# A change to a kernel

A Trainium2 kernel in raw Bass. Each change is traced through the code before it is run; then its result is given, and at the end why.

## The inputs

From the reference program:

~~~python
D_MODEL = 1024
BATCH = 1
SEQ = 2048
DEPTH = 1
HEAD_DIM = 64
ATTN_GROUPS = ((128, 1), (512, 4), (2048, 16))
N_ATTN_GROUPS = len(ATTN_GROUPS)
HEADS_PER_GROUP = 8
N_ATTN_HEADS = N_ATTN_GROUPS * HEADS_PER_GROUP
ATTN_OUT_WIDTH = HEADS_PER_GROUP * HEAD_DIM
QKV_WIDTH = 3 * N_ATTN_HEADS * HEAD_DIM
BLOCK = 128
REL_BUCKETS = 32
REL_MAX_DIST = 2048
SSM_WIDTH = D_MODEL // 2
SSM_GROUP = 16
SSM_GROUPS = SSM_WIDTH // SSM_GROUP
SSM_STATE = 64
IN_WIDTH = QKV_WIDTH + SSM_WIDTH + 2 * D_MODEL
N_EXPERTS = 32
TOP_K = 4
D_FF = D_MODEL
SWIGLU_LIMIT = 7.0
SWIGLU_ALPHA = 1.702
EPS = 1e-6
kernel_name = "hybrid_dilated_attn_s5_moe_block"
~~~

The reference program's inputs, by name, type and shape:

~~~text
x: float32 [1, 2048, 1024]
g_mix: float32 [1, 1024]
w_in: float32 [1, 1024, 7168]
q_gain: float32 [1, 3, 64]
k_gain: float32 [1, 3, 64]
rel_bias: float32 [32, 24]
ssm_a_re: float32 [1, 32, 64]
ssm_a_im: float32 [1, 32, 64]
ssm_log_dt: float32 [1, 32]
ssm_b_re: float32 [1, 32, 64, 16]
ssm_b_im: float32 [1, 32, 64, 16]
ssm_c_re: float32 [1, 32, 16, 64]
ssm_c_im: float32 [1, 32, 16, 64]
ssm_d: float32 [1, 512]
w_glu: float32 [1, 512, 512]
b_glu: float32 [1, 512]
w_attn_proj: float32 [1, 512, 1024]
w_ssm_proj: float32 [1, 512, 1024]
w_out: float32 [1, 1024, 1024]
g_ffn: float32 [1, 1024]
w_router: float32 [1, 1024, 32]
b_router: float32 [1, 32]
w_gate_up: float32 [1, 32, 1024, 2048]
b_gate_up: float32 [1, 32, 2048]
w_down: float32 [1, 32, 1024, 1024]
b_down: float32 [1, 32, 1024]
~~~

## The kernel

This version passes the check below. Parts that the changes do not touch are left out, as marked.

~~~python
import math
from contextlib import ExitStack
import numpy as np
import concourse.bass as bass
from concourse import mybir
ALU = mybir.AluOpType
ACT = mybir.ActivationFunctionType
AX = mybir.AxisListType
F32 = mybir.dt.float32
F32R = mybir.dt.float32r
I32 = mybir.dt.int32
U32 = mybir.dt.uint32
ds = bass.ds
P = 128
D = 1024
KD = D // P
S = 2048
NT = S // P
DH = 64
GROUPS = ((128, 1), (512, 4), (2048, 16))
HG = 8
AW = HG * DH
NFT = AW // P
# ... lines 24 to 31 left out
RW = DH + 2
SW = 512
SG, SC, SN = 32, 16, 64
PAIRS = SG // 2
# ... lines 36 to 52 left out
class Tools:
# ... lines 54 to 57 left out
    def sb(self, name, shape, dt=F32):
        return self.ctx.enter_context(self.nc.sbuf_tensor(f"{self.tag}_{name}", list(shape), dt))
    def ps(self, name, shape=(P, 512), dt=F32):
        return self.ctx.enter_context(self.nc.psum_tensor(f"{self.tag}_{name}", list(shape), dt))
# ... lines 62 to 72 left out
    def sems(self, names):
        return [self.sem(n) for n in names.split()]
# ... lines 75 to 86 left out
def make_constants(nc, ident, upper, ones):
    with ExitStack() as ctx:
        t_ = Tools(nc, ctx, "cst")
        filled, made = t_.sems("filled made")
        with nc.Block() as block:
            @block.gpsimd
            def _(pool):
                pool.memset(ident[:, :], 0.0).then_inc(filled, 1)
# ... lines 95 to 97 left out
                pool.affine_select(out=ident[:, :], in_=ident[:, :], compare_op=ALU.not_equal, fill=1.0, base=0,
# ... lines 99 to 102 left out
def project(nc, x, g_row, w_in, ident, ssm, rel_bias, onehot, prm, rho, s5_d, rows_d, rep_d, u_d, qkv_d, gate_d,
# ... lines 104 to 114 left out
    BP = 4
# ... lines 116 to 149 left out
        bank = 4 + j % 2 if post == "c11" else j
# ... lines 151 to 182 left out
]
# ... lines 184 to 208 left out
    with ExitStack() as ctx:
        t_ = Tools(nc, ctx, "prj")
# ... lines 211 to 224 left out
        hss, hms, hrms, hrstd = (t_.sb(n, [P, 2, HG]) for n in ("hss", "hms", "hrms", "hrstd"))
        pt = [t_.ps(f"t{h}") for h in range(2)]
        po = [t_.ps(f"p{n}") for n in range(6)]
# ... lines 228 to 231 left out
        u_lead, map_lead = t_.sems("u_lead map_lead")
        (g_in, ss_ready, ms_ready, rms_ready, rstd_ready, h_ready, turned, high_ready, low_ready, wh_ready, wl_ready,
         w_free, mm, act_done, dve_done, gated, q_done, summed, sq_ready, hss_ready, hms_ready, hrms_ready,
         hrstd_ready) = t_.sems(
            "g_in ss_ready ms_ready rms_ready rstd_ready h_ready turned high_ready low_ready wh_ready wl_ready "
            "w_free mm act_done dve_done gated q_done summed sq_ready hss_ready hms_ready hrms_ready hrstd_ready")
        (sum_in, sum_step, sum_ready, sum_out, comb_ready, comb_out, a12_out, blk_step, blk_sum, blk_high,
         blk_ready) = t_.sems("sum_in sum_step sum_ready sum_out comb_ready comb_out a12_out blk_step blk_sum blk_high blk_ready")
        tab_out = [t_.sem(f"tab_out{z}") for z in range(2)]
        zeroed, pads_out = t_.sems("zeroed pads_out")
        (prm_in, dt_ready, step, decay_known, rho_ready, tab_ready, hot_in, negated, rows_mm, rows_saved,
         rows_out, rep_out) = t_.sems("prm_in dt_ready step decay_known rho_ready tab_ready hot_in negated rows_mm rows_saved "
                             "rows_out rep_out")
        cpad_out = [t_.sem(f"cpad_out{z}") for z in range(2)]
        (c_in, step_p, blocks_ready, cpad_ready, inm_ready, in_turned, first_mm, inT_saved, first_saved, inT_out,
         first_out, step_f) = t_.sems("c_in step_p blocks_ready cpad_ready inm_ready in_turned first_mm inT_saved first_saved inT_out "
# ... lines 248 to 260 left out
        rel = xt[0][0:BUCKETS + 1, 0:NG * HG]
        hot = [t[0:BUCKETS + 1, at:at + STEPS_W] for t, at in ((xt[0], 128), (xt[1], 0), (xt[1], 512))]
        rows = [t[0:HG, at:at + STEPS_W] for t, at in ((xt[2], 0), (xt[2], 512), (gb, 0))]
# ... lines 264 to 281 left out
        def splits_at(g):
            x, j = divmod(g, NJ)
# ... lines 284 to 291 left out
        with nc.Block() as block:
            @block.gpsimd
            def _(pool):
# ... lines 295 to 303 left out
                def row_sums(n):
                    xl, xu, z = xt
                    lo, hi = slice(0, AW), slice(AW, D)
# ... lines 307 to 357 left out
            def _(sp):
                def load_slice(s):
                    x, kk = divmod(s, KH)
# ... lines 361 to 371 left out
                def load_x(n):
# ... lines 373 to 376 left out
                    else:
                        pair, upper = divmod(n - 2 * NJ, 2)
# ... lines 379 to 387 left out
                def store_rows_of(n):
                    xl, xu, z = xt
                    lo, hi = slice(0, AW), slice(AW, D)
# ... lines 391 to 394 left out
                def store_row_sums(n):
                    xl, xu, z = xt
                    lo, hi = slice(0, AW), slice(AW, D)
# ... lines 398 to 449 left out
                def store_rows():
                    sp.wait_ge(rows_saved, NG)
                    for g in range(NG):
                        sp.dma_start(rows_d[g * HG:(g + 1) * HG, :], rows[g]).then_inc(rows_out, 16)
# ... lines 454 to 528 left out
            def _(pe):
                def turn(b):
                    pe.wait_ge(h_ready, b + 1)
                    for h in range(2):
                        if b:
                            pe.wait_ge(low_ready, 2 * (b - 1) + h + 1)
                        for k in range(4):
                            last = pe.transpose(pt[h][:, k * P:(k + 1) * P],
                                                xt[b % XR][:, (4 * h + k) * P:(4 * h + k + 1) * P], ident[:, :])
                        last.then_inc(turned, 1)
                def turn_block(i):
# ... lines 540 to 542 left out
                    for k in range(4):
                        last = pe.transpose(pt[i % 2][:, k * P:(k + 1) * P], src[:, k * P:(k + 1) * P], ident[:, :])
                    last.then_inc(turned, 1)
                def pair(p):
# ... lines 547 to 550 left out
                    for k in range(KT):
                        for r in range(2):
                            n = 2 * k + r
                            last = pe.transpose(pt[0][:, n * P:(n + 1) * P], inm[z][:, r, k * P:(k + 1) * P], ident[:, :])
# ... lines 555 to 564 left out
                for g in range(NSTEP):
                    x, j = divmod(g, NJ)
# ... lines 567 to 579 left out
                    for kk in range(KH):
# ... lines 581 to 586 left out
                        if mats[q][0] == GATE:
                            cols = slice(j * P, (j + 1) * P)
                            pairs = ((w[:, cols], h[:, kk, :]), (w[:, cols], l[:, kk, :]), (wlow[:, cols], h[:, kk, :]))
                        else:
                            toks = slice(j * P, (j + 1) * P)
                            pairs = ((h[:, kk, toks], w), (h[:, kk, toks], wlow), (l[:, kk, toks], w))
                        for n, (lhs, rhs) in enumerate(pairs):
                            last = pe.matmul(bank(g)[:, :], lhs, rhs, start=(start and kk == 0 and n == 0),
                                             stop=(kk == KH - 1 and n == 2), skip_group_check=True)
# ... lines 596 to 603 left out
                    if g == at(BIAS, 8):
                        pe.wait_ge(negated, 1)
                        pe.wait_ge(low_ready, NB1)
                        for n in range(NG):
                            if n == 2:
                                pe.wait_ge(rows_saved, 1)
                            pe.matmul(pt[n % 2][0:HG, 0:STEPS_W], rel[:, n * HG:(n + 1) * HG], hot[n], start=True,
                                      stop=True).then_inc(rows_mm, 1)
            @block.scalar
            def _(act):
# ... lines 614 to 626 left out
                def high(i):
# ... lines 628 to 633 left out
                def split(s):
                    act.wait_ge(raw_in[s % RAW], 16 * (s // RAW) + 16)
                    if s >= RING:
                        x, kk = divmod(s - RING, KH)
# ... lines 638 to 642 left out
                def sum_high(n):
                    o, kks = SUMMED[n // 2][0], slice(n % 2 * 2, n % 2 * 2 + 2)
# ... lines 645 to 707 left out
                high(0)
                high(1)
# ... lines 710 to 713 left out
                high(2)
                high(3)
                left = list(range(len(outs)))
                for g in range(NSTEP + 4):
# ... lines 718 to 720 left out
                    if g in TILE_AT:
                        b = TILE_AT[g]
                        high(2 * b)
                        high(2 * b + 1)
# ... lines 725 to 734 left out
                    if g in block_at:
                        high(block_at[g])
# ... lines 737 to 750 left out
            def _(dve):
                tt, tsc, stt = dve.tensor_tensor, dve.tensor_scalar, dve.scalar_tensor_tensor
                def mean(b):
                    z = slice(b % 2, b % 2 + 1)
# ... lines 755 to 761 left out
                def normalise(b):
                    z = slice(b % 2, b % 2 + 1)
# ... lines 764 to 770 left out
                def low(i):
                    half, o, j = blocks_[i]
                    part = (slice(None), slice(None), slice(j * P, (j + 1) * P))
# ... lines 774 to 789 left out
                def head_means(g):
                    if g in out_of and out_of[g] in q_no:
                        i = q_no[out_of[g]]
                        dve.wait_ge(sq_ready, i + 1)
                        dve.tensor_reduce(hss[:, i % 2, :], sq[:, :].rearrange("p (h d) -> p h d", h=HG), AX.X,
                                          ALU.add).then_inc(hss_ready, 1)
                        dve.wait_ge(hss_ready, i + 1)
                        tsc(hms[:, i % 2, :], hss[:, i % 2, :], 1.0 / DH, EPS, ALU.mult, ALU.add).then_inc(hms_ready, 1)
                def head_scales(g):
                    if g in out_of and out_of[g] in q_no:
# ... lines 800 to 804 left out
                        heads = ot[e % OR][:, :].rearrange("p (h d) -> p h d", h=HG)
                        tt(heads, heads, hrstd[:, i % 2, :].unsqueeze(2).to_broadcast([P, HG, DH]),
                           ALU.mult).then_inc(q_done, 1)
                go_blk = Steps(dve, blk_step)
                def sum_op(n):
                    o, x, y, op = SUMMED[n // 8]
                    part, what = ((0, 0), (0, 1), (0, 2), (1, 0), (1, 1), (1, 2), (0, 3), (1, 3))[n % 8]
                    kks = slice(part * 2, part * 2 + 2)
# ... lines 813 to 829 left out
                go = Steps(dve, step)
# ... lines 831 to 847 left out
                def maps():
                    t4 = vv[8:12]
                    one, two = slice(0, PAIRS), slice(PAIRS, 2 * PAIRS)
# ... lines 851 to 939 left out
                def table(b):
                    ct, sn = tabs[b % 2]
                    q = slice(b * BP, (b + 1) * BP)
# ... lines 943 to 961 left out
                def bias_rows():
                    for g in range(NG):
                        dve.wait_ge(rows_mm, g + 1)
                        dve.tensor_copy(rows[g], pt[g % 2][0:HG, 0:STEPS_W]).then_inc(rows_saved, 1)
                def blocks(p):
                    for h in range(2):
                        rows, cols = slice(SN * h, SN * (h + 1)), slice(SC * h, SC * (h + 1))
                        dve.tensor_copy(bblk[p % 2][rows, 0, cols], br[rows, p, :]).then_inc(blocks_ready, 1)
                        tsc(bblk[p % 2][rows, 1, cols], bi[rows, p, :], -1.0, None, ALU.mult).then_inc(blocks_ready, 1)
                def save_pair(p):
# ... lines 972 to 978 left out
                    tt(skip, ident[0:2 * SC, 0:SC], ident[0:2 * SC, SC:2 * SC], ALU.add)
# ... lines 980 to 997 left out
                low(0)
                low(1)
# ... lines 1000 to 1003 left out
                low(2)
                low(3)
                making_maps, making_tables = maps(), tables()
                for g in range(NSTEP + 3):
# ... lines 1008 to 1010 left out
                    if g in TILE_AT:
                        b = TILE_AT[g]
                        low(2 * b)
                        low(2 * b + 1)
# ... lines 1015 to 1021 left out
                    if g in block_at:
                        low(block_at[g])
# ... lines 1024 to 1044 left out
def s5(nc, u_d, ident, rho, s5_d, y_out, loads, early, rows0):
    tab_d, cpad_d, inT_d, first_d = s5_d
    BP = 4
    NB = PAIRS // BP
# ... lines 1049 to 1051 left out
    with ExitStack() as ctx:
        t_ = Tools(nc, ctx, "s5")
# ... lines 1054 to 1069 left out
        ps_t = t_.ps("t", (P, 4, P))
        ps_x = [t_.ps(f"x{z}", (P, 2, 2, NC)) for z in range(2)]
        ps_y = [t_.ps(f"y{z}", (P, 2, W)) for z in range(2)]
        ps_o = [t_.ps(f"o{z}", (P, 4, NC)) for z in range(2)]
        next_in, half_ordered = t_.sems("next_in half_ordered")
        tok_in = [None] + [t_.sem(f"tok_in{f}") for f in range(1, NB)]
        tab_in, map_in, cpad_in, f_in, y_stored = ([t_.sem(f"{n}{z}") for z in range(2)] for n in (
            "tab_in", "map_in", "cpad_in", "f_in", "y_stored"))
        (ordered, zeroed, u_turned, u8_ready, x_mm, x_saved, step_v, rotated, scanned, st_ready, y_mm, y_saved, o_turned,
         o_saved) = t_.sems(
            "ordered zeroed u_turned u8_ready x_mm x_saved step_v rotated scanned st_ready y_mm y_saved o_turned "
            "o_saved")
        with nc.Block() as block:
            @block.sync
            def _(sp):
                tokens = u_d.rearrange("(p j) c -> p j c", j=TS)
                def load_tok(f):
                    cols = slice(f * P, (f + 1) * P)
                    sp.dma_start(tok[:, :, cols], tokens[:, :, cols]).then_inc(tok_in[f], 16)
                def load_maps(b):
                    q = slice(b * BP, (b + 1) * BP)
# ... lines 1091 to 1104 left out
                def load_outputs(b):
                    q = slice(b * BP, (b + 1) * BP)
# ... lines 1107 to 1114 left out
                def store(b):
                    sp.wait_ge(o_saved, 4 * (b + 1))
# ... lines 1117 to 1124 left out
                for b in range(2, NB):
                    load_maps(b)
                for b in range(2, NB):
# ... lines 1128 to 1133 left out
                for b in range(NB):
                    store(b)
                sp.wait_ge(next_in, 16 * len(loads))
                for z in range(2):
                    sp.wait_ge(y_stored[z], 16 * NB // 2)
            @block.gpsimd
            def _(pool):
# ... lines 1141 to 1154 left out
                for b in range(1, NB):
                    order(b)
            @block.tensor
            def _(pe):
                def turn_inputs(p):
                    b, q = divmod(p, BP)
# ... lines 1161 to 1166 left out
                    for h in range(2):
                        for k in range(KT):
                            steps = ust[b % 2][:, 2 * q + h, k * JT:(k + 1) * JT, :]
                            last = pe.transpose(ps_t[:, 2 * h + k, :], steps.rearrange("p j c -> p (j c)"), ident[:, :])
                    last.then_inc(u_turned, 1)
                def chunk_states(p):
                    b, q = divmod(p, BP)
# ... lines 1174 to 1183 left out
                    for r in range(2):
                        for h in range(2):
                            rows = slice(SN * h, SN * (h + 1))
# ... lines 1187 to 1219 left out
                def turn_outputs(b):
                    pe.wait_ge(y_saved, BP * b + BP)
                    for n in range(4):
                        i = 4 * b + n
                        if i >= 2:
                            pe.wait_ge(o_saved, i - 1)
                        for j in range(4):
                            last = pe.transpose(ps_o[i % 2][:, j, :], tok[:, 4 * n + j, b * P:(b + 1) * P], ident[:, :])
# ... lines 1228 to 1230 left out
                for b in range(NB):
# ... lines 1232 to 1234 left out
                    if b + 2 < NB:
                        forward(b + 2)
                turn_outputs(NB - 1)
            @block.scalar
            def _(act):
                def save_inputs(p):
                    b, q = divmod(p, BP)
# ... lines 1242 to 1265 left out
                for b in range(NB):
                    save_outputs(b)
                    if b + 2 < NB:
                        forward(b + 2)
            @block.vector
            def _(dve):
                tt, stt = dve.tensor_tensor, dve.scalar_tensor_tensor
                go = Steps(dve, step_v)
                def scan(b):
                    z = b % 2
                    ct, sn = tab[z][:, 0, :, :], tab[z][:, 1, :, :]
                    q = slice(b * BP, (b + 1) * BP)
# ... lines 1278 to 1295 left out
                    go(tt(rt[3], re, sn, ALU.mult))
                    if b >= 2:
                        dve.wait_ge(y_mm, BP * (b - 1))
                    n = NC - 1
                    for h in range(2):
                        rows = slice(SN * h, SN * (h + 1))
                        tt(st[z][rows, h, 0, :, 1:], rt[0][rows, :, 0:n], rt[1][rows, :, 0:n], ALU.subtract)
                        last = stt(st[z][rows, h, 1, :, 1:], rt[2][rows, :, 0:n], -1.0, rt[3][rows, :, 0:n], ALU.mult,
                                   ALU.subtract)
                    go(last)
                    dve.sem_inc(st_ready, 1)
                def flat(t):
                    return t[:, :, :, :].rearrange("p r q n -> p (r q n)")
                def save_yT(b):
                    if b >= 2:
                        dve.wait_ge(y_stored[b % 2], 16 * (b // 2))
                    for n in range(4):
                        i = 4 * b + n
                        dve.wait_ge(o_turned, i + 1)
                        dve.tensor_copy(yT[b % 2][:, :].rearrange("p (n j) -> p j n", j=TS)[:, 4 * n:4 * n + 4, :],
                                        ps_o[i % 2][:, :, :]).then_inc(o_saved, 1)
                for b in range(2):
                    scan(b)
                for b in range(NB):
                    if b + 2 < NB:
                        scan(b + 2)
                    save_yT(b)
def bucket_onehot():
    hot = np.zeros((BUCKETS + 1, len(GROUPS), STEPS_W), np.float32)
    exact = BUCKETS // 2
    for g, (window, dilation) in enumerate(GROUPS):
        steps = 2 * P - 1 - np.arange(STEPS_W)
        inside = (steps >= 0) & (steps <= window // dilation)
        dist = np.clip(steps, 0, None) * dilation
        far = exact + (np.log(np.maximum(dist, 1).astype(np.float32) / exact) / np.log(MAX_DIST / exact)
                       * (BUCKETS - exact)).astype(np.int32)
        bucket = np.where(dist < exact, dist, np.minimum(far, BUCKETS - 1))
        hot[bucket[inside], g, np.nonzero(inside)[0]] = 1.0
        hot[BUCKETS, g] = np.where(inside, 0.0, MASKED)
    return hot
def shifted_bias(rep_d, g):
    return bass.AP(rep_d.tensor, rep_d.offset + g * HG * STEPS_W + P - 1,
                   [[len(GROUPS) * HG * STEPS_W - 1, P], [STEPS_W, HG], [1, 2 * P]])
def attention(nc, qkv_d, gains, rep_d, ident, pieces, spare, early, rows0, y_src, att_d):
    NB, PR = 6, 3
    AO = 4
    blocks = [(0, b * P, 1, b == 0) for b in range(NT)]
    blocks += [(1, b * 4 * P + r, 4, b == 0) for r in range(4) for b in range(NT // 4)]
    blocks += [(2, r, 16, True) for r in range(16)]
    NBL = len(blocks)
    PB = HG // 2
    NU = NBL * PB
    with ExitStack() as ctx:
        t_ = Tools(nc, ctx, "att")
        bias = [early[:, :].rearrange("p (h s) -> p h s", h=HG)]
        bias += [t_.sb(f"bias{g}", [P, HG, 2 * P]) for g in range(1, len(GROUPS))]
        blk = [rows0[:, :].rearrange("p (i n) -> p i n", i=3)]
        blk += [spare[:, r * 3 * AW:(r + 1) * 3 * AW].rearrange("p (i n) -> p i n", i=3) for r in range(NB - 1)]
        qz = [t_.sb(f"qz{z}", [P, HG, P]) for z in range(2)]
        kT = [t_.sb(f"kT{z}", [P, NFT, 2 * P]) for z in range(2)]
# ... lines 1356 to 1374 stand in the diff
            return n < NBL and not blocks[n][3]
        kept = [sum(goes_on(m + 1) for m in range(n)) for n in range(NBL + 1)]
        with nc.Block() as block:
            @block.sync
            def _(sp):
                def load(n):
                    g, row, step, _ = blocks[n]
                    if n >= NB:
                        sp.wait_ge(pv_mm, PB * (n - NB + 2))
                    sp.dma_start(blk[n % NB][:, :, :], qkv_d[g, row:row + (P - 1) * step + 1:step, :, :]).then_inc(
                        blk_in[n % NB], 16)
                def load_bias(g):
                    sp.dma_start(bias[g][:, :, :], shifted_bias(rep_d, g)).then_inc(bias_in[g], 16)
                for n in range(1, NB - 1):
                    load(n)
                for g in range(1, len(GROUPS)):
                    load_bias(g)
                for n in range(NBL):
                    if n + NB - 1 < NBL:
                        load(n + NB - 1)
                    if n % 2 == 0 and n // 2 < len(pieces):
                        r = n // 2
                        if r >= PR:
                            sp.wait_ge(low, r - PR + 1)
                        sp.dma_start(raw[r % PR][:, :], pieces[r][0]).then_inc(raw_in[r % PR], 16)
                    if n == NT + 1:
# ... lines 1401 to 1407 stand in the diff
                for z in range(AO):
                    sp.wait_ge(ao_out[z], 16 * len(range(z, NBL, AO)))
            @block.gpsimd
            def _(pool):
                for z in range(2):
                    pool.memset(qz[z][:, :, :], 0.0).then_inc(zeros, 1)
                t_.clear_used(pool)
                for n in range(NBL):
                    if goes_on(n + 1):
                        pool.wait_ge(k_ready, n + 1)
                        if n:
                            pool.wait_ge(s_mm, PB * n)
                        pool.tensor_copy(kT[(n + 1) % 2][:, :, 0:P], kT[n % 2][:, :, P:2 * P]).then_inc(k_kept, 1)
                    if n % 2 and n // 2 < len(pieces):
                        r = n // 2
                        _, h, l = pieces[r]
                        pool.wait_ge(raw_in[r % PR], 16 * (r // PR) + 16)
                        pool.tensor_copy(h, raw[r % PR][:, :]).then_inc(high, 1)
                        pool.wait_ge(high, r + 1)
                        pool.tensor_tensor(l, raw[r % PR][:, :], h.bitcast(F32), ALU.subtract).then_inc(low, 1)
            @block.tensor
            def _(pe):
                def turn_q(n):
                    if n:
                        pe.wait_ge(blk_in[n % NB], 16 * (n // NB) + (16 if n % NB else 0))
                        pe.wait_ge(k_ready, n)
                    for f in range(NFT):
                        last = pe.transpose(qk[:, f, :], blk[n % NB][:, 0, f * P:(f + 1) * P], ident[:, :])
                    last.then_inc(q_turned, 1)
                def turn_k(n):
                    pe.wait_ge(q_ready, 2 * n + 2)
                    for f in range(NFT):
                        last = pe.transpose(qk[:, f, :], blk[n % NB][:, 1, f * P:(f + 1) * P], ident[:, :])
                    last.then_inc(k_turned, 1)
                def scores(u):
                    n, j = divmod(u, PB)
                    off = first(n)
                    if j == 0:
                        pe.wait_ge(k_ready, n + 1)
                        if not off:
                            pe.wait_ge(k_kept, kept[n])
                    if u >= 3:
                        pe.wait_ge(s_read, 2 * (u - 3) + 2)
                    for e in range(2):
                        last = pe.matmul(sb[u % 3][:, e, off:], qz[n % 2][:, 2 * j + e, :], kT[n % 2][:, j, off:],
                                         start=True, stop=True)
                    last.then_inc(s_mm, 1)
                def turn_p(u):
                    n = u // PB
                    pe.wait_ge(p_ready, 2 * u + 2)
                    if u >= 2:
                        pe.wait_ge(pt_ready, u - 1)
                    for e in range(2):
                        for k in range(first(n) // P, 2):
                            last = pe.transpose(tb[u % 2][:, e, k * P:(k + 1) * P], pp[u % 3][:, e, k * P:(k + 1) * P],
                                                ident[:, :])
                    last.then_inc(t_mm, 1)
                def values(u):
# ... lines 1466 to 1493 stand in the diff
                act.wait_ge(zeros, 2)
                def save_q(n):
                    act.wait_ge(q_turned, n + 1)
                    for e in range(2):
                        rows = slice(DH * e, DH * e + DH)
                        act.activation(qz[n % 2][rows, e:HG:2, :], qk[rows, :, :], ACT.Copy).then_inc(q_ready, 1)
                def probabilities(u):
                    n, j = divmod(u, PB)
                    off = first(n)
                    for e in range(2):
                        h = 2 * j + e
                        act.wait_ge(s_read, 2 * u + e + 1)
                        if e == 0 and u >= 3:
# ... lines 1507 to 1525 stand in the diff
                                         ALU.mult).then_inc(gain_ready, 1)
                dve.wait_ge(gain_ready, 1)
                def save_k(n):
                    g = blocks[n][0]
                    dve.wait_ge(k_turned, n + 1)
                    dve.tensor_scalar(kT[n % 2][:, :, P:2 * P], qk[:, :, :], gains[1][:, g:g + 1], None,
                                      ALU.mult).then_inc(k_ready, 1)
                def add_bias(u):
                    n, j = divmod(u, PB)
                    off = first(n)
                    if j == 0 and n and blocks[n][0] != blocks[n - 1][0]:
                        dve.wait_ge(bias_in[blocks[n][0]], 16)
                    if j == 0 and n >= AO:
                        dve.wait_ge(ao_out[n % AO], 16 * (n // AO))
                    dve.wait_ge(s_mm, u + 1)
                    if u >= 3:
                        dve.wait_ge(p_ready, 2 * (u - 3) + 2)
                    for e in range(2):
                        h = 2 * j + e
                        dve.tensor_tensor_reduce(sc[u % 3][:, e, off:], sb[u % 3][:, e, off:],
                                                 bias[blocks[n][0]][:, h, off:], 1.0, MASKED, ALU.add, ALU.min,
                                                 ao[n % AO][:, h, DH:DH + 1]).then_inc(s_read, 1)
                def save_p(u):
                    off = first(u // PB)
                    dve.wait_ge(t_mm, u + 1)
# ... lines 1551 to 1564 stand in the diff
    NO = D // P
    NG = len(GROUPS)
    COMBINE_AT, TURN_AT, SPLIT_AT = ((2, 3, 4, 5), (0, 1, 3, 4)), ((3, 4, 5, 6), (1, 3, 4, 5)), (1, 0)
    GLU_AT = {2: (0, 1), 4: (2, 3)}
    GATED_AT, LOAD_AT = (3, 5), ((2, 3, 4, 5), (1, 2, 4, 5))
    GR, MR, OB = 3, 3, 4
    with ExitStack() as ctx:
        t_ = Tools(nc, ctx, "mix")
        ring = [t_.sb(f"ring{r}", [P, 2, CH]) for r in range(GR)]
        gh, gl, wsh, wsl, wah, wal = weights
        a_at, c_at, m_at = KA * CH, KA * CH + 2 * NG * HG * RW, KA * CH + 2 * NG * HG * RW + 2 * AW
        y = early[:, :].rearrange("p (k n) -> p k n", k=KA)
        yh, yl, ah, al = ([t_.sb(f"{n}{z}", [P, KA, CH], F32R) for z in range(2)] for n in ("yh", "yl", "ah", "al"))
        sg = [spare[:, z * CH:(z + 1) * CH] for z in range(2)]
        mx = [rows0[:, r * CH:(r + 1) * CH] for r in range(MR)]
        tb = [t_.sb(f"tb{z}", [P, CH]) for z in range(2)]
        bg = t_.sb("bg", [P, KA])
        a = [[spare[:, a_at + n * HG * RW:a_at + (n + 1) * HG * RW].rearrange("p (h w) -> p h w", h=HG)
              for n in range(z * NG, (z + 1) * NG)] for z in range(2)]
        low, den, rden = ([spare[:, at + z * HG:at + (z + 1) * HG] for z in range(2)]
                          for at in (2 * CH + 2 * HG * n for n in range(3)))
        dif, wgt, part = ([spare[:, at + z * NG * HG:at + (z + 1) * NG * HG].rearrange("p (g h) -> p g h", g=NG)
                           for z in range(2)] for at in (2 * CH + 6 * HG + 2 * NG * HG * n for n in range(3)))
        comb, (m1, m2) = ([spare[:, at + n * AW:at + (n + 1) * AW] for n in range(2)] for at in (c_at, m_at))
        pg = [t_.ps(f"g{z}") for z in range(2)]
        pt = [t_.ps(f"t{z}", (P, NFT, P)) for z in range(2)]
        po = [t_.ps(f"o{z}") for z in range(OB)]
        ring_in = [t_.sem(f"ring_in{r}") for r in range(GR)]
        a_in = [t_.sem(f"a_in{z}") for z in range(2)]
        mx_out = [t_.sem(f"mx_out{r}") for r in range(MR)]
        (bg_in, y_in, yh_ready, yl_ready, glu_mm, sig, gated, y2h_ready, y2l_ready, step, added,
         dif_ready, w_ready, combined, turned, ah_ready, al_ready, mm, weighed_a, weighed_b, mx_ready, wo_in) = t_.sems(
            "bg_in y_in yh_ready yl_ready glu_mm sig gated y2h_ready y2l_ready step added "
            "dif_ready w_ready combined turned ah_ready al_ready mm weighed_a weighed_b mx_ready wo_in")
        with nc.Block() as block:
            @block.sync
            def _(sp):
                def load_gates(t):
                    c, o = divmod(t, NO)
                    r = t % GR
                    if t >= GR:
                        sp.wait_ge(weighed_a, t - GR + 1)
                        sp.wait_ge(weighed_b, t - GR + 1)
                    sp.dma_start(ring[r][:, :, :], gate_d[:, o:2 * NO:NO, c * CH:(c + 1) * CH]).then_inc(ring_in[r], 16)
                def load_y(c):
                    sp.wait_ge(y2l_ready, KA * c)
                    sp.dma_start(y[:, :, :], yT_d[:, :, c * CH:(c + 1) * CH]).then_inc(y_in, 16)
                def load_att(n):
                    if n >= 2:
                        sp.wait_ge(combined, n - 1)
                    for g in range(NG):
                        sp.dma_start(a[n % 2][g][:, :, :].rearrange("p h w -> p (h w)"),
                                     att_d[g, n * P:(n + 1) * P, :]).then_inc(a_in[n % 2], 16)
                def store(t):
                    c, o = divmod(t, NO)
                    sp.wait_ge(mx_ready, t + 1)
                    sp.dma_start(mixed_d[:, o, c * CH:(c + 1) * CH], mx[t % MR][:, :]).then_inc(mx_out[t % MR], 16)
                load_att(0)
                load_att(1)
                sp.dma_start(bg[:, :], b_glu).then_inc(bg_in, 16)
# ... lines 1625 to 1658 left out
            def _(pe):
                def turn(n):
# ... lines 1661 to 1663 left out
                    for f in range(NFT):
                        last = pe.transpose(pt[n % 2][:, f, :], comb[n % 2][:, f * P:(f + 1) * P], ident[:, :])
# ... lines 1666 to 1782 left out
            def _(dve):
# ... lines 1784 to 1796 left out
                chain = Steps(dve, step)
                def compare(n):
                    z = n % 2
                    dve.wait_ge(a_in[z], 16 * NG * (n // 2) + 16 * NG)
                    m = [x[:, :, DH] for x in a[z]]
                    chain(tt(low[z][:, :], m[0], m[1], ALU.min))
                    chain(tt(low[z][:, :], low[z][:, :], m[2], ALU.min))
                    for g in range(NG):
                        last = tt(dif[z][:, g, :], low[z][:, :], m[g], ALU.subtract)
                    last.then_inc(dif_ready, 1)
                def combine(n):
                    z = n % 2
                    dve.wait_ge(w_ready, n + 1)
                    for g in range(NG):
                        last = tt(part[z][:, g, :], wgt[z][:, g, :], a[z][g][:, :, DH + 1], ALU.mult)
# ... lines 1812 to 1815 left out
                    chain(tt(part[z][:, :, :], wgt[z][:, :, :], rden[z][:, :].unsqueeze(1).to_broadcast([P, NG, HG]),
                             ALU.mult))
                    def weighted(dst, g):
                        return tt(dst[:, :].rearrange("p (h d) -> p h d", h=HG), a[z][g][:, :, 0:DH],
                                  part[z][:, g, :].unsqueeze(2).to_broadcast([P, HG, DH]), ALU.mult)
# ... lines 1821 to 1828 left out
                def save(n):
                    part_ = (slice(None), slice(None), slice(n % NBLK * P, (n % NBLK + 1) * P))
# ... lines 1831 to 1892 left out
def route(nc, x, mixed_d, w, early, g_row, w_router, b_router, ident, upper, ones, acc_d, h2_d, slots_d,
          table_d):
    with ExitStack() as ctx:
        t_ = Tools(nc, ctx, "rt")
# ... lines 1897 to 1918 left out
        both, upto, before, above = (t_.sb(n, [P, NK, NE]) for n in ("both", "upto", "before", "above"))
# ... lines 1920 to 1924 left out
        po = [[t_.ps(f"o{z}{h}") for h in range(2)] for z in range(2)]
        pt = [t_.ps(f"t{h}") for h in range(2)]
        pl, pr = t_.ps("l"), t_.ps("r")
# ... lines 1928 to 1931 left out
        (wh_ready, wl_ready, mh_ready, ml_ready, c_in, iot, mm, x1_ready, step, ms_ready, rms_ready, h2_ready, turned, h2T_ready, lg_mm, ex_in,
         ex_ready, mask_ready, rank_mm, rank_read, pay_ready, pay_free, sc_out, cnt_mm, fin, tab_out) = t_.sems(
            "wh_ready wl_ready mh_ready ml_ready c_in iot mm x1_ready step ms_ready rms_ready h2_ready turned h2T_ready lg_mm ex_in "
            "ex_ready mask_ready rank_mm rank_read pay_ready pay_free sc_out cnt_mm fin tab_out")
        rows = lambda ap, t: ap[ds(t * P, P), :]
        with nc.Block() as block:
# ... lines 1938 to 2009 left out
            def _(pe):
# ... lines 2011 to 2025 left out
                def turn(t, z):
                    pe.wait_ge(h2_ready, t + 3)
                    for h in range(2):
                        if h == 0:
                            pe.wait_ge(h2T_ready, 2 * t + 2)
                        for k in range(4):
                            last = pe.transpose(pt[h][:, k * P:(k + 1) * P],
                                                h2[z][:, (4 * h + k) * P:(4 * h + k + 1) * P], ident[:, :])
# ... lines 2034 to 2092 left out
            def _(dve):
# ... lines 2094 to 2148 left out
                def tile(i, z, more):
                    t = 2 * i + z
                    chain = Steps(dve, step, FRONT + PER * t)
# ... lines 2152 to 2161 left out
                normalise(0, 0, 0, Steps(dve, step), True)
# ... lines 2163 to 2169 left out
                choose(NT - 1, 1, Steps(dve, step, FRONT + PER * (NT - 1)))
                chain = Steps(dve, step, PER * NT)
# ... lines 2172 to 2222 left out
def experts(nc, ident, w_gu, b_gu, w_down, b_down, h2_d, acc_d, slots_d, table_d):
# ... lines 2224 to 2226 left out
    with ExitStack() as ctx:
        t_ = Tools(nc, ctx, "ex")
# ... lines 2229 to 2248 left out
        down = [t_.ps(f"d{n}") for n in range(B6)]
        gu = [t_.ps(f"g{j}") for j in range(2)]
        wg_in = [t_.sem(f"wg_in{r}") for r in range(RAW)]
        wd_in = [t_.sem(f"wd_in{r}") for r in range(RAW)]
        (tab_in, sl0_in, b_in, bd_in, wgh_ready, wgl_ready, wdh_ready, wdl_ready, gu_mm, down_mm, gu_read, act_ready, gate_read, sig,
         part_ready, lower, prod, at_step, turned, xh_ready, xl_ready, sl_in, g_in, cur_ready, b_ready, y_ready, y_scaled, y_out,
         y_free, pos_ready, lim_in, inside_ready, rows_in, rows_high, rows_split, own_ready, chosen_ready) = t_.sems(
# ... lines 2256 to 2281 left out
        with nc.Block() as block:
# ... lines 2283 to 2398 left out
            def _(pe):
                pe.sem_inc(down_mm, 1)
                ends = numbers(pe)
                def turn(i, b, nb, size=LARGE):
                    g, h = divmod(b, 2)
                    if b >= 2 and size is not None and not four_banks(size):
                        pe.wait_ge(xl_ready, B6 * i + b - 1)
                    for k in range(4):
                        last = pe.transpose(turn_bank(b, size)[:, k * P:(k + 1) * P],
                                            xg[:, g, (4 * h + k) * P:(4 * h + k + 1) * P], ident[:, :])
# ... lines 2409 to 2432 left out
                def add_row(out, m, cols):
                    pe.matmul(out[0:m, :], chosen[:, 0:m], biases_[:, cols], start=False, stop=False)
                def down_product(i, f, g, ng, size):
# ... lines 2436 to 2443 left out
                    for h in range(2):
                        out, cols = down[2 * g + h], slice(h * 512, (h + 1) * 512)
                        if stacked(g, size):
                            for m, w in ((P, wdh), (P // 2, wdl)) if f == 0 else ((P // 2, wdl), (P, wdh)):
                                if f == NF - 1 and m == P and picked(size):
                                    add_row(out, P // 2, cols)
                                last = pe.matmul(out[0:m, :], ath[z][:, g * P:g * P + m], w[z][:, cols],
                                                 start=(f == 0 and m == P), stop=(f == NF - 1 and m == P))
                            continue
                        for a, w in ((ath, wdh), (ath, wdl), (atl, wdh)):
                            if f == NF - 1 and a is atl and picked(size):
                                add_row(out, P, cols)
                            last = pe.matmul(out[:, :], a[z][:, g * P:(g + 1) * P], w[z][:, cols],
# ... lines 2457 to 2489 left out
            def _(act):
# ... lines 2491 to 2504 left out
                def save_x(i, nb, size=LARGE):
                    for b in range(nb):
                        g, h = divmod(b, 2)
# ... lines 2508 to 2516 left out
                def weigh(i, size):
# ... lines 2518 to 2520 left out
                    for b in (2, 3, 0, 1):
                        g, h = divmod(b, 2)
# ... lines 2523 to 2529 left out
                def tile(i, size):
# ... lines 2531 to 2539 left out
                    for f in range(NF):
# ... lines 2541 to 2551 left out
                        di, nf = divmod(f + 2, NF)
                        split_gate_up(i + di, nf, 2 * NF * i + 2 * f + 2)
                        di, nf = divmod(f + 1, NF)
# ... lines 2555 to 2570 left out
            def _(dve):
# ... lines 2572 to 2576 left out
                tsc(biases_[2 * NE:, :], ident[2 * NE:, 0:1].to_broadcast([P - 2 * NE, D]), 0.0, None,
# ... lines 2578 to 2590 left out
                def save_x(i, nb, size=LARGE):
                    for b in range(nb):
                        g, h = divmod(b, 2)
                        part = (slice(None), slice(4 * h, 4 * h + 4), slice(g * P, (g + 1) * P))
# ... lines 2595 to 2597 left out
                def tile(i, size):
                    nb = 2 * -(-size // P)
                    w, tail = slice(0, size), (nb // 2 - 1) * P
# ... lines 2601 to 2645 left out
                def add_lower(i, nb, size):
                    for b in range(nb - 2, nb):
                        g, h = divmod(b, 2)
                        cols = slice(h * 512, (h + 1) * 512)
                        dve.wait_ge(lower, 2 * i + h + 1)
                        stt(y[0:P // 2, g, cols], down[b][P // 2:P, :], cur[0:P // 2, g, 1:2].bitcast(F32),
                            y[0:P // 2, g, cols], ALU.mult, ALU.add).then_inc(y_ready, counts_for(b, nb))
                def add_bias(i, nb, size):
# ... lines 2654 to 2656 left out
                    for b in range(nb):
                        g, h = divmod(b, 2)
                        cols = slice(h * 512, (h + 1) * 512)
                        if stacked(g, size):
                            tt(y[0:P // 2, g, cols], down[b][0:P // 2, :], bd[0:P // 2, cols], ALU.add).then_inc(lower, 1)
                        else:
                            tt(y[:, g, cols], down[b][:, :], bd[:, cols], ALU.add).then_inc(y_ready, counts_for(b, nb))
                    if stacked(nb // 2 - 1, size):
                        for b in range(nb - 2, nb):
                            g, h = divmod(b, 2)
                            cols = slice(h * 512, (h + 1) * 512)
                            dve.wait_ge(lower, 2 * i + h + 1)
                            tt(y[0:P // 2, g, cols], down[b][P // 2:P, :], y[0:P // 2, g, cols],
# ... lines 2670 to 2679 left out
def hybrid_layer(nc, a, acc_d):
# ... lines 2681 to 2685 left out
    att_d = scratch("att_d", [len(GROUPS), S, HG * RW])
    yT_d = scratch("yT_d", [P, SW // P, S])
    mixed_d = scratch("mixed_d", [P, KD, S])
    rows_d = scratch("rows_d", [len(GROUPS) * HG, STEPS_W])
    rep_d = scratch("rep_d", [P, len(GROUPS) * HG * STEPS_W])
# ... lines 2691 to 2697 left out
    with ExitStack() as outer:
        keep = Tools(nc, outer, "k")
        ident, upper, ones = (keep.sb(n, [P, P]) for n in ("ident", "upper", "ones"))
        make_constants(nc, ident, upper, ones)
        with ExitStack() as over:
# ... lines 2703 to 2706 left out
            project(nc, a["x"], a["g_mix"], a["w_in"], ident,
# ... lines 2708 to 2712 left out
            loads = [(rows0[:, :].rearrange("p (i n) -> p i n", i=3), qkv_d[0, 0:P, :, :]),
                     (early[:, :].rearrange("p (h s) -> p h s", h=HG), shifted_bias(rep_d, 0))]
            loads += [(dst[DH * h:DH * (h + 1), :], src) for h in range(2)
                      for dst, src in zip(gains, (a["q_gain"], a["k_gain"]))]
            s5(nc, u_d, ident, rho, s5_d, yT_d, loads, early, rows0)
            spare = Tools(nc, over, "wo").sb("spare", [P, KD * D])
            with ExitStack() as ctx:
# ... lines 2720 to 2727 left out
                attention(nc, qkv_d, gains, rep_d, ident, pieces, spare, early, rows0, yT_d[:, :, 0:CH], att_d)
                mix(nc, ident, yT_d, att_d, gate_d, weights, a["b_glu"], a["w_out"], spare, early, rows0,
                    a["x"][0:P, :], mixed_d)
            route(nc, a["x"], mixed_d, spare[:, :].rearrange("p (k n) -> p k n", k=KD), early, a["g_ffn"], a["w_router"], a["b_router"], ident,
                  upper, ones, acc_d, h2_d, slots_d, table_d)
        experts(nc, ident, a["w_gu"], a["b_gu"], a["w_down"], a["b_down"], h2_d, acc_d, slots_d, table_d)
# ... lines 2734 to 2742 left out
def kernel(x, g_mix, w_in, q_gain, k_gain, rel_bias, ssm_a_re, ssm_a_im, ssm_log_dt, ssm_b_re, ssm_b_im, ssm_c_re,
# ... lines 2744 to 2748 left out
    slots = np.zeros((SLOTS, 2), np.int32)
# ... lines 2750 to 2776 left out
~~~

## The check

Each version is built for the chip and then run in the instruction-level simulator with its race detector on. The run must end, and the outputs must be finite and agree with the reference within bounds. A version can fail by a data race, a semaphore race, a deadlock, NaN or inf, wrong values, a read of memory that it has not written, or a refusal by the build. The simulator fills memory that was never written with NaN and refuses most reads of bytes that still belong to an earlier tile.

## Change 1, to the kernel above

~~~diff
--- before.py
+++ after.py
@@ -1356,19 +1356,20 @@
         sc = [t_.sb(f"sc{z}", [P, 2, 2 * P]) for z in range(3)]
         pp = [t_.sb(f"pp{z}", [P, 2, 2 * P]) for z in range(3)]
         ppT = [t_.sb(f"ppT{z}", [P, 2, 2 * P]) for z in range(3)]
+        oT = [t_.sb(f"oT{z}", [P, P]) for z in range(2)]
         ao = [t_.sb(f"ao{z}", [P, HG, RW]) for z in range(AO)]
         raw = [t_.sb(f"raw{r}", [P, 2 * AW]) for r in range(PR)]
         sb = [t_.ps(f"s{z}", (P, 2, 2 * P)) for z in range(3)]
         tb = [t_.ps(f"t{z}", (P, 2, 2 * P)) for z in range(2)]
-        ob = [t_.ps(f"o{z}") for z in range(2)]
+        ob, obT = (t_.ps(n, (P, 4, P)) for n in ("o", "oT"))
         qk = t_.ps("qk", (P, NFT, P))
         blk_in = [t_.sem(f"blk_in{r}") for r in range(NB)]
         ao_out = [t_.sem(f"ao_out{z}") for z in range(AO)]
         raw_in = [t_.sem(f"raw_in{r}") for r in range(PR)]
         bias_in = [t_.sem(f"bias_in{g}") for g in range(len(GROUPS))]
         (y0_in, gain_ready, high, low, zeros, q_turned, q_ready, k_turned, k_ready, k_kept, s_mm, s_read, p_ready, t_mm, pt_ready, pv_mm,
-         o_saved) = t_.sems("y0_in gain_ready high low zeros q_turned q_ready k_turned k_ready k_kept s_mm s_read p_ready t_mm "
-                            "pt_ready pv_mm o_saved")
+         ot_ready, o_mm, o_saved) = t_.sems("y0_in gain_ready high low zeros q_turned q_ready k_turned k_ready k_kept s_mm s_read p_ready t_mm "
+                            "pt_ready pv_mm ot_ready o_mm o_saved")
         def first(n):
             return P if blocks[n][3] else 0
         def goes_on(n):
@@ -1401,7 +1402,7 @@
                         sp.wait_ge(s_read, 2 * PB * NT)
                         sp.dma_start(early[:, :].rearrange("p (k n) -> p k n", n=CH), y_src).then_inc(y0_in, 16)
                     g, row, step, _ = blocks[n]
-                    sp.wait_ge(o_saved, n + 1)
+                    sp.wait_ge(o_saved, PB * (n + 1))
                     sp.dma_start(att_d[g, row:row + (P - 1) * step + 1:step, :],
                                  ao[n % AO][:, :, :].rearrange("p h w -> p (h w)")).then_inc(ao_out[n % AO], 16)
                 sp.wait_ge(y0_in, 16)
@@ -1466,28 +1467,36 @@
                     n, j = divmod(u, PB)
                     k0 = first(n) // P
                     pe.wait_ge(pt_ready, u + 1)
-                    if j == 0 and n >= 2:
-                        pe.wait_ge(o_saved, n - 1)
-                    for e in range(2):
-                        cols = slice((2 * j + e) * DH, (2 * j + e + 1) * DH)
-                        for k in range(k0, 2):
-                            last = pe.matmul(ob[n % 2][:, cols], ppT[u % 3][:, e, k * P:(k + 1) * P],
-                                             blk[(n - 1 + k) % NB][:, 2, cols], start=(k == k0), stop=(k == 1))
+                    if u >= 4:
+                        pe.wait_ge(ot_ready, u - 3)
+                    for k in range(k0, 2):
+                        for e in range(2):
+                            cols = slice((2 * j + e) * DH, (2 * j + e + 1) * DH)
+                            last = pe.matmul(obT[DH * e:DH * (e + 1), u % 4, :], blk[(n - 1 + k) % NB][:, 2, cols],
+                                             ppT[u % 3][:, e, k * P:(k + 1) * P], start=(k == k0), stop=(k == 1),
+                                             skip_group_check=True)
                     last.then_inc(pv_mm, 1)
+                def turn_o(u):
+                    pe.wait_ge(ot_ready, u + 1)
+                    if u >= 4:
+                        pe.wait_ge(o_saved, u - 3)
+                    pe.transpose(ob[:, u % 4, :], oT[u % 2][:, :], ident[:, :]).then_inc(o_mm, 1)
                 turn_q(0)
                 turn_k(0)
-                for step in range(NU + 3):
+                for step in range(NU + 5):
                     n, j = divmod(step, PB)
                     if step < NU:
                         scores(step)
-                    if n + 1 < NBL:
+                    if step < NU and n + 1 < NBL:
                         if j == 0:
                             turn_q(n + 1)
                         elif j == 2:
                             turn_k(n + 1)
                     if 0 <= step - 2 < NU:
                         turn_p(step - 2)
-                    if 0 <= step - 3:
+                    if 0 <= step - 5:
+                        turn_o(step - 5)
+                    if 0 <= step - 3 < NU:
                         values(step - 3)
             @block.scalar
             def _(act):
@@ -1507,19 +1516,20 @@
                             act.wait_ge(t_mm, u - 2)
                         act.activation(pp[u % 3][:, e, off:], sc[u % 3][:, e, off:], ACT.Exp, bias=ao[n % AO][:, h, DH:DH + 1],
                                        scale=-1.0, accum_out=ao[n % AO][:, h, DH + 1:DH + 2]).then_inc(p_ready, 1)
-                def save_o(n):
-                    act.wait_ge(pv_mm, PB * (n + 1))
-                    act.activation(ao[n % AO][:, :, 0:DH], ob[n % 2][:, :].rearrange("p (h d) -> p h d", h=HG),
+                def save_o(u):
+                    n, j = divmod(u, PB)
+                    act.wait_ge(o_mm, u + 1)
+                    act.activation(ao[n % AO][:, 2 * j:2 * j + 2, 0:DH], ob[:, u % 4, :].rearrange("p (h d) -> p h d", h=2),
                                    ACT.Copy).then_inc(o_saved, 1)
                 save_q(0)
-                for u in range(NU):
+                for u in range(NU + 6):
                     n, j = divmod(u, PB)
-                    probabilities(u)
-                    if j == 0 and n + 1 < NBL:
-                        save_q(n + 1)
-                    if j == 3 and n:
-                        save_o(n - 1)
-                save_o(NBL - 1)
+                    if u < NU:
+                        probabilities(u)
+                        if j == 0 and n + 1 < NBL:
+                            save_q(n + 1)
+                    if u >= 6:
+                        save_o(u - 6)
             @block.vector
             def _(dve):
                 dve.scalar_tensor_tensor(gains[1][:, :], gains[0][:, :], -(DH ** -0.5), gains[1][:, :], ALU.mult,
@@ -1551,14 +1561,21 @@
                     if u >= 3:
                         dve.wait_ge(pv_mm, u - 2)
                     dve.tensor_copy(ppT[u % 3][:, :, off:], tb[u % 2][:, :, off:]).then_inc(pt_ready, 1)
+                def save_ot(u):
+                    dve.wait_ge(pv_mm, u + 1)
+                    if u >= 2:
+                        dve.wait_ge(o_mm, u - 1)
+                    dve.tensor_copy(oT[u % 2][:, :], obT[:, u % 4, :]).then_inc(ot_ready, 1)
                 save_k(0)
-                for step in range(NU + 2):
+                for step in range(NU + 4):
                     n, j = divmod(step, PB)
                     if step < NU:
                         add_bias(step)
-                    if j == 2 and n + 1 < NBL:
+                    if step < NU and j == 2 and n + 1 < NBL:
                         save_k(n + 1)
-                    if step >= 2:
+                    if step >= 4:
+                        save_ot(step - 4)
+                    if 2 <= step < NU + 2:
                         save_p(step - 2)
 def mix(nc, ident, yT_d, att_d, gate_d, weights, b_glu, w_out, spare, early, rows0, x_rows, mixed_d):
     KA = AW // P
~~~

### Trace

1. The diff, hunk by hunk.
   - Tiles: adds `oT[0..1]`, [P, P] F32, 2 × 512 = 1024 bytes per partition. `ob` changes from two one-bank tensors to one (P, 4, P) tensor, and `obT` of the same shape is added. Adds semaphores `ot_ready` and `o_mm`.
   - Store on sync: `o_saved` threshold changes from n + 1 to PB * (n + 1).
   - PE `values(u)`: swaps the operands, writes `obT[DH * e:DH * (e + 1), u % 4, :]`, waits on `ot_ready`.
   - PE `turn_o(u)`: transposes `oT[u % 2]` into `ob[:, u % 4, :]`. The loop runs to NU + 5.
   - ACT `save_o(u)`: now per head pair, reads `ob[:, u % 4, :]`, writes two heads of `ao`. The loop runs to NU + 6.
   - DVE `save_ot(u)`: copies `obT[:, u % 4, :]` to `oT[u % 2]`. The loop runs to NU + 4.

2. PSUM space. `sb` is 3 × (2 × 256 × 4 = 2048 bytes), `tb` 2 × 2048, `qk` 4 × 128 × 4 = 2048. `ob` and `obT` are 4 × 128 × 4 = 2048 bytes each. The total is 3 + 2 + 1 + 2 = 8 banks, so it fits. All four slots of `obT` lie in one bank, and so do all four of `ob`. SBUF grows by 1 KiB, and its total cannot be formed from the printed lines.

3. Is the new product right? `lhsT` is the V block [128 keys, 64] and `rhs` is `ppT` [128 keys, 128 queries]. The output is therefore [64, 128] at partitions 0-63 for e = 0 and 64-127 for e = 1, starts that are multiples of 32. Both operands are F32 SBUF and the output is F32 PSUM. `oT` then holds (e, d) by query, and its transpose is query by (e, d). `rearrange("p (h d) -> p h d", h=2)` lands it in heads 2j and 2j + 1. The values are right.

4. Do the `start` flags of e = 0 and e = 1 destroy one another, since k is the outer loop? With k0 = 0 the order is (k0, e0 start), (k0, e1 start), (k1, e0), (k1, e1). The PSUM page of the Trainium skill gives the clear as the bank times the written quadrants. e = 0 clears quadrants 0 and 1, and e = 1 clears 2 and 3, so neither touches the other. Other slots lose bits but not data, and their groups were closed by earlier `values` calls. For a first block k0 = 1, so start and stop sit on one matmul. This closes.

5. First trips and slot reuse. `values(4)` rewrites slot 0 after `ot_ready >= 1`, so `save_ot(0)` is done. `turn_o(4)` rewrites `ob` slot 0 after `o_saved >= 1`. `save_ot(2)` rewrites `oT[0]` after `o_mm >= 1`, so `turn_o(0)` is done. `turn_o(u)` reads `oT[u % 2]` after `ot_ready >= u + 1`. Each byte range is protected and written before it is read.

6. Deadlock? Take step 20. DVE `save_ot(16)` needs pv_mm 17 (`values(16)`, PE step 19) and o_mm 15 (`turn_o(14)`, PE step 19). PE step 19 needs `ot_ready` 15 for `turn_o(14)`, given by DVE step 18, and `pt_ready` 17 from `save_p(16)`, also DVE step 18. ACT `save_o(14)` in iteration 20 needs o_mm 15, from PE step 19. `turn_o(15)` in PE step 20 needs o_saved 12, which is `save_o(11)` in ACT iteration 17. Every wait points to an earlier step.
   The tail has `values(NU-1)` at PE step NU + 2, `save_ot(NU-1)` at DVE step NU + 3, `turn_o(NU-1)` at PE step NU + 4 and `save_o(NU-1)` at ACT iteration NU + 5. All lie inside the ranges.

7. Store and reuse of `ao`. Block n's four `save_o` calls bring `o_saved` to 4(n + 1), which is the new threshold. Block 0 stores at 4. `add_bias` on block 4 waits for `ao_out[0] >= 16`; that store needs `save_o(3)`, ACT iteration 9, before unit 16. `load(n)` still waits on `pv_mm`, which still counts one per unit, so V blocks are not freed early. `ppT` reuse through `pv_mm >= u - 2` also still holds. `o_mm` is raised only by PE and `ot_ready` only by DVE, so no wait has mixed sources.

8. Can PE write the `obT` bank while DVE reads it? Take u = 17, PE step 20. `values(17)` waits for `pt_ready >= 18` and `ot_ready >= 14`. Just before it, `turn_o(15)` waits for `ot_ready >= 16`. So DVE has finished `save_ot(15)` and `save_p(17)`, which is the end of DVE step 19. DVE step 20 runs `add_bias(20)` after s_mm 21 (PE's first act in step 20), then `save_ot(16)`, whose waits are pv_mm >= 17 (`values(16)`, PE step 19) and o_mm >= 15 (PE step 19). Neither side waits for the other: `values(17)` does not require `save_ot(16)`, which would be ot_ready 17, and `save_ot(16)` does not require pv_mm 18.
   `values(17)` writes slot 1 on partitions 0-127, and `save_ot(16)` reads slot 0 on partitions 0-127. The bytes differ, but bank and all four quadrants are the same.

9. Does separation by bytes suffice? The PSUM page says it does not: a TensorE write and a VectorE read of one bank and quadrant at once collide even at disjoint columns, the hardware does not arbitrate, and guarding must be by bank and quadrant. The old `ob[n % 2]` put writer and reader in different banks, with a wait on `o_saved` before a bank was reused. The new slot index u % 4 gives depth inside one bank only.

10. Is there an indirect ordering? The links from DVE to PE are `s_read`, `pt_ready`, `ot_ready` and `k_ready`. In PE step 20 `scores(20)` asks s_read 36, `add_bias(17)`. `turn_p(18)` asks p_ready 38 from ACT, which rests on `add_bias(18)`. On a block's first step, `turn_q` asks a `k_ready` from an earlier DVE step. All of these lie before `save_ot(16)`. The pair stays unordered.

11. Same question for `ob`. `turn_o(15)` in PE step 20 writes slot 3 after o_saved >= 12. ACT `save_o(13)` in iteration 19 reads slot 1 and waits only for o_mm 14. PE has passed p_ready 38, so ACT has finished iteration 17 and `probabilities(18)`; `save_o(12)` and `save_o(13)` may still be running. That is a TensorE write against a ScalarE read of one bank, again unordered.

12. Weighing. Arithmetic, flags, counts, slot reuse and loop ends hold up. The earliest fault is the `obT` bank: `values(1)` against `save_ot(0)`. `save_ot(0)` needs only pv_mm 1 and falls in DVE step 4, and `values(1)` falls in PE step 4 with no wait on `ot_ready`. The missing order is certain in the code, and actual overlap is likely because both fall in the same step. The `ob` pair follows. The remaining doubt is whether the race detector works by bank or only by bytes. The forecast is a PSUM bank conflict between PE and DVE.

Verdict before the run: it fails with a data race (chance of passing: 22 in 100).

### Result

The version failed with a data race.

~~~text
PsumBankConflict: PSUM bank conflict (core 0): DVE READ(att_oT) and the earlier PE WRITE(att_oT) both use PSUM bank 6, partitions 0-31, and nothing orders them: the earlier instruction is PE instruction #5450 and engine DVE is only synchronized with PE instructions through #5443.
Prior Instruction I-15854 :  PE Matmult wait:S[att_pt_ready]>=2 out=[dt.float32@att_oT_set+128:[[512, 64], [1, 128]]] in=[dt.float32@att_ppT1_set+128:[[512, 128], [1, 128]], dt.float32@sp_rows0_set+1152:[[1536, 128], [1, 64]]] start_tensor_calc=True stop_tensor_calc=True tile_size=(128, 64) tile_position=(0, 0) 
Current Instruction I-21025 : DVE TensorCopy wait:S[att_pv_mm]>=1 out=[dt.float32@att_oT0_set:[[128, 128], [1, 128]]] in=[dt.float32@att_oT_set:[[512, 128], [1, 128]]]  update:S[att_ot_ready]++1
~~~

## Trying a fix

Step 12 named this pair: att_oT+128 is `values(1)` waiting pt_ready>=2, and the DVE read waiting pv_mm>=1 is `save_ot(0)`. Bank 6 needs whole-bank ordering through `ot_ready`. Step 11's `ob` pair needs the same through `o_saved`; no ninth bank exists.

~~~diff
--- before.py
+++ after.py
@@ -1468,6 +1468,6 @@
                     k0 = first(n) // P
                     pe.wait_ge(pt_ready, u + 1)
-                    if u >= 4:
-                        pe.wait_ge(ot_ready, u - 3)
+                    if u:
+                        pe.wait_ge(ot_ready, u)
                     for k in range(k0, 2):
                         for e in range(2):
@@ -1479,6 +1479,6 @@
                 def turn_o(u):
                     pe.wait_ge(ot_ready, u + 1)
-                    if u >= 4:
-                        pe.wait_ge(o_saved, u - 3)
+                    if u:
+                        pe.wait_ge(o_saved, u)
                     pe.transpose(ob[:, u % 4, :], oT[u % 2][:, :], ident[:, :]).then_inc(o_mm, 1)
                 turn_q(0)
~~~

Each write to either bank now follows the previous unit's read. The risk is deadlock: `values(u)` in PE step u + 3 needs `save_ot(u - 1)` of DVE step u + 3, whose `add_bias` needs only scores issued earlier in that PE step. `turn_o(u)` in step u + 5 needs `save_o(u - 1)` of ACT iteration u + 5, whose scores and `turn_q` also precede it. No space changes. A fault in unprinted lines remains possible. Chance of passing: 88 in 100.

The patched version passed the check.

The pass confirms that ordering each `obT` and `ob` write after the previous unit's read is enough for this check, on the simulator and not on a chip. It cures the fault and gives up PE's run-ahead inside each bank; the `o_saved` hunk was not tested alone. The try's "needs only scores" is false: `add_bias` also waits for `p_ready`, and at some units for `ao_out` or `bias_in`. On the steps with `save_k`, DVE also waits for `k_turned` before it reaches `save_ot`. A bank taken from `tb`, with a tighter `pt_ready` wait in `turn_p`, could give `obT` a second bank; this was not run, and `ob` would still need its own order.

## Why change 1 failed

The PSUM page of the Trainium skill gives the rule: guard by bank × quadrant, not by address. Before the change `ob[n % 2]` put consecutive blocks in two banks, and the `o_saved` wait held back a bank's next writer until its last read had ended.

A run on a chip goes wrong if the accesses overlap: the page reports `PSUM_COLLISION`, status 1004 and wrong read data.

The trace in hindsight. The forecast before the first run was right. Steps 8 and 9 decided it, and step 12 named the very pair in the message.

Step 6 is false in "Every wait points to an earlier step": `add_bias(20)` waits for `s_mm` >= 21, which `scores(20)` gives in PE step 20, the same step. There is still no cycle there, since `scores(20)` is PE's first act of that step.

The result settles the doubt in step 12: the detector works by bank and partitions, not only by bytes.

The second fault, `turn_o` writing the `ob` bank while ACT's `save_o` reads it, was not the one reported and was not run alone. The patched version lacks it: `ob` keeps its four slots, and `if u:` makes `turn_o(u)` wait for `o_saved` >= u.

To carry over. When PSUM buffers that alternated between banks become slots of one bank, check every access on one engine against every access on another by bank and quadrant, reads against reads included; a wait sized for the reuse of one slot leaves the latest accesses to the other slots unordered.
